# A change to a kernel

A Trainium2 kernel in Tile. Each change is traced through the code before it is run; then its result is given, and at the end why.

## The inputs

From the reference program:

~~~python
D_MODEL = 1024
BATCH = 1
SEQ = 1024
DEPTH = 1
N_MIXERS = 2
N_HYENA_LAYERS = (DEPTH + N_MIXERS - 1) // N_MIXERS
N_NA_LAYERS = DEPTH // N_MIXERS
GRID_W = 64
RMS_EPS = 1e-6
HY_SHORT_CONV = 3
HY_EMB_DIM = 33
HY_N_BANDS = (HY_EMB_DIM - 1) // 2
HY_FILTER_WIDTH = 64
HY_FAST_DECAY_PCT = 0.3
HY_SLOW_DECAY_PCT = 1.5
HY_DECAY_TARGET = 1e-2
NA_HEADS = 16
NA_HEAD_DIM = D_MODEL // NA_HEADS
NA_KH = 8
NA_KW = 16
FFN_HIDDEN = -(-8 * D_MODEL // (3 * 256)) * 256
kernel_name = "hybrid_hyena_natten_encoder"
_drawn_inputs = setup_inputs
def setup_inputs(seed: int = 0) -> dict:
    key = jax.random.key(seed)
    ks = iter(jax.random.split(key, 40))
    nrm = lambda shape, scale: scale * jax.random.normal(next(ks), shape, jnp.float32)
    D, F, NH, NN = D_MODEL, FFN_HIDDEN, N_HYENA_LAYERS, N_NA_LAYERS
    base_decay = jnp.abs(jnp.linspace(math.log(HY_DECAY_TARGET) / HY_SLOW_DECAY_PCT,
                                      math.log(HY_DECAY_TARGET) / HY_FAST_DECAY_PCT, D, dtype=jnp.float32))
    return {
        "x": nrm((BATCH, SEQ, D), 1.0),
        "norm_mix": 1.0 + nrm((DEPTH, D), 0.02),
        "norm_ffn": 1.0 + nrm((DEPTH, D), 0.02),
        "norm_final": 1.0 + nrm((D,), 0.02),
        "hy_w_in": nrm((NH, D, 3 * D), D ** -0.5),
        "hy_b_in": nrm((NH, 3 * D), 0.02),
        "hy_conv_w": nrm((NH, HY_SHORT_CONV, 3 * D), HY_SHORT_CONV ** -0.5),
        "hy_conv_b": nrm((NH, 3 * D), 0.02),
        "hy_f_w1": nrm((NH, HY_EMB_DIM, HY_FILTER_WIDTH), HY_EMB_DIM ** -0.5),
        "hy_f_b1": nrm((NH, HY_FILTER_WIDTH), 0.02),
        "hy_f_w2": nrm((NH, HY_FILTER_WIDTH, HY_FILTER_WIDTH), HY_FILTER_WIDTH ** -0.5),
        "hy_f_b2": nrm((NH, HY_FILTER_WIDTH), 0.02),
        "hy_f_w3": nrm((NH, HY_FILTER_WIDTH, HY_FILTER_WIDTH), HY_FILTER_WIDTH ** -0.5),
        "hy_f_b3": nrm((NH, HY_FILTER_WIDTH), 0.02),
        "hy_f_freq": 1.0 + nrm((NH, HY_FILTER_WIDTH), 0.02),
        "hy_f_wout": nrm((NH, HY_FILTER_WIDTH, 2 * D), HY_FILTER_WIDTH ** -0.5),
        "hy_decay": base_decay * (1.0 + nrm((NH, 2, D), 0.05)),
        "hy_skip": nrm((NH, D), 0.5),
        "hy_w_out": nrm((NH, D, D), D ** -0.5),
        "hy_b_out": nrm((NH, D), 0.02),
        "na_w_qkv": nrm((NN, D, 3 * D), D ** -0.5),
        "na_b_qkv": nrm((NN, 3 * D), 0.02),
        "na_rpb": nrm((NN, NA_HEADS, 2 * NA_KH - 1, 2 * NA_KW - 1), 0.02),
        "na_w_o": nrm((NN, D, D), D ** -0.5),
        "na_b_o": nrm((NN, D), 0.02),
        "ffn_w_gate": nrm((DEPTH, D, F), D ** -0.5),
        "ffn_w_up": nrm((DEPTH, D, F), D ** -0.5),
        "ffn_w_down": nrm((DEPTH, F, D), F ** -0.5),
    }
def setup_inputs(seed=0):
    import zlib
    import numpy as np
    out = dict(_drawn_inputs(seed))
    spreads = {}
    factors = {'norm_mix': 3.148,
     'norm_ffn': 12.898,
     'norm_final': 8.961,
     'hy_b_in': 3.52,
     'hy_conv_b': 3.364,
     'hy_f_b1': 8.0,
     'hy_f_b2': 8.0,
     'hy_f_b3': 8.0,
     'hy_f_freq': 8.0,
     'hy_decay': 3.354,
     'hy_b_out': 22.552}
    for name, (base, spread) in spreads.items():
        noise = np.random.default_rng([zlib.crc32(name.encode()), seed]).standard_normal(out[name].shape)
        drawn = base * np.exp(spread * noise) if base else spread * noise
        out[name] = __import__('jax').numpy.asarray(drawn.astype(out[name].dtype))
    for name, factor in factors.items():
        out[name] = (out[name] * factor).astype(out[name].dtype)
    return out
~~~

## The kernel

This version passes the check below.

~~~python
from contextlib import ExitStack
import numpy as np
import concourse.bass as bass
import concourse.tile as tile
from concourse import mybir
from concourse.masks import make_identity
from concourse._compat import with_exitstack
F32 = mybir.dt.float32
F32R = mybir.dt.float32r
AF = mybir.ActivationFunctionType
ALU = mybir.AluOpType
AX = mybir.AxisListType
D = 1024
L = 1024
F = 2816
P = 128
NB = 8
TCKW = dict(schedule_with_timeline_sim=True)
POS = (0, 1, 3, 6, 4, 5, 7, 2)
KAPPA = float(np.sqrt(0.5))
EPS = 1e-6
MAGIC = 12582912.0
INV2PI = float(np.float32(1.0 / (2.0 * np.pi)))
PI_IN = float(np.nextafter(np.float32(np.pi), np.float32(0)))
def _two_pi_parts():
    c1 = np.float32(6.28125)
    rest = 2.0 * np.pi - float(c1)
    c2 = np.float32(np.round(rest * 2.0**21) / 2.0**21)
    c3 = np.float32(rest - float(c2))
    return float(c1), float(c2), float(c3)
def constants():
    m = np.arange(P)
    j = np.arange(NB)
    k = np.arange(P)
    n = NB * m[:, None] + j[None, :]
    num = (2 * k + 1)[None, None, :] * n[:, :, None]
    ang = np.pi * (num % 4096) / 2048.0
    c, s = np.cos(ang), np.sin(ang)
    fwd = np.stack([c, -s, s], axis=1).astype(np.float32)
    ct = np.transpose(c, (2, 1, 0)) / 1024.0
    st = np.transpose(s, (2, 1, 0)) / 1024.0
    inv = np.stack([ct, -st], axis=1).astype(np.float32)
    f32 = np.float32
    t = (np.arange(L, dtype=f32) / f32(L - 1)).astype(f32)
    w = (f32(2.0 * np.pi) * np.arange(L, dtype=f32) / f32(L)).astype(f32)
    b0, b1 = f32(1e-4), f32(15.0)
    step = (np.arange(16, dtype=f32) / f32(15)).astype(f32)
    bands = (b0 * (f32(1.0) - step) + b1 * step).astype(f32)
    bands[-1] = b1
    bw = (bands[None, :] * w[:, None]).astype(f32).astype(np.float64)
    feat = np.concatenate([t[:, None], np.cos(bw), -np.sin(bw)], axis=1).astype(f32)
    order = (NB * m[None, :] + j[:, None]).reshape(-1)
    fp = feat[order].T
    feat2 = np.concatenate([fp[:, :512], fp[:, 512:]], axis=0)
    negt = -t[n]
    return {
        "fwd": np.ascontiguousarray(fwd),
        "inv": np.ascontiguousarray(inv),
        "feat": np.ascontiguousarray(feat2),
        "negt": np.ascontiguousarray(negt),
    }
@with_exitstack
def hyena_ffn_kernel(ctx: ExitStack, tc: tile.TileContext, a: dict, out: bass.AP):
    nc = tc.nc
    V, S, G, T = nc.vector, nc.scalar, nc.gpsimd, nc.tensor
    xv = a["x"][0].rearrange("(m j) d -> m j d", j=NB)
    ov = out[0].rearrange("(m j) d -> m j d", j=NB)
    TERMS = ((0, 0), (0, 1), (1, 0))
    sb = ctx.enter_context(tc.tile_pool(name="sb", bufs=1))
    ps = ctx.enter_context(tc.tile_pool(name="ps", bufs=2, space=bass.MemoryType.PSUM))
    def mm_psum(name):
        return ps.tile([P, 1024], F32, tag="mm", name=name)
    def cv_psum(name):
        return ps.tile([P, 1024], F32, tag="cv", name=name)
    def slot(tag, name, shape=(1024,), dt=F32):
        return sb.tile([P, *shape], dt, tag=tag, name=name)
    def small(name, *shape, tag=None, bufs=1, dt=F32):
        return sb.tile([P, *shape], dt, tag=tag or name, name=name, bufs=bufs)
    def load(dst, src):
        return nc.sync.dma_start(dst, src).ins
    def split(hi, lo, src, eng=None):
        S.copy(hi, src)
        (eng or V).tensor_tensor(lo, src, hi.bitcast(F32), ALU.subtract)
    u2 = [
        [slot(f"u{part}{th}", f"u{part}{th}", (NB, 512), F32R) for th in range(2)]
        for part in "hl"
    ]
    def gemm(pt, w, k, first, last, halves=(0, 1)):
        for ti, (wi, ui) in enumerate(TERMS):
            for h in halves:
                T.matmul(
                    pt[:, h * 512 : (h + 1) * 512],
                    w[wi],
                    u2[ui][h][:, k, :],
                    start=first and ti == 0,
                    stop=last and ti == len(TERMS) - 1,
                )
    def split_dma(hi, lo, src):
        S.copy(hi, src)
        S.activation(lo, hi.bitcast(F32), AF.Copy, scale=-1.0)
        return G.dma_start(lo.bitcast(F32), src, accum_op=ALU.add).ins
    def split_y(i, src, eng=None):
        for th in range(2):
            split(u2[0][th][:, i, :], u2[1][th][:, i, :], src[:, th * 512 : (th + 1) * 512], eng)
    ident = small("ident", P)
    make_identity(nc, ident)
    ones = small("ones", 1)
    V.memset(ones, 1.0)
    warm = small("warm", 1)
    S.sqrt(warm, ones)
    def rstd_of(ss, n, nm):
        w = small(nm, 4 * n, tag=f"rs{n}", bufs=2)
        sc, rt, r0, q = (w[:, i * n : (i + 1) * n] for i in range(4))
        V.tensor_scalar(sc, ss, 1.0 / D, EPS, ALU.mult, ALU.add)
        S.sqrt(rt, sc)
        V.reciprocal(r0, rt)
        V.scalar_tensor_tensor(q, sc, -0.5, r0, ALU.mult, ALU.mult)
        V.tensor_tensor(q, q, r0, ALU.mult)
        V.scalar_tensor_tensor(r0, q, 1.5, r0, ALU.add, ALU.mult)
        return r0
    def norm_transpose(xt, gb, rs, j, xn):
        V.scalar_tensor_tensor(xn, xt, rs, gb, ALU.mult, ALU.mult)
        pt = cv_psum(f"tp{j}")
        for k in range(NB):
            T.transpose(pt[:, k * P : (k + 1) * P], xn[:, k * P : (k + 1) * P], ident)
        th, js = j // 4, slice(j % 4 * P, (j % 4 + 1) * P)
        split(u2[0][th][:, :, js], u2[1][th][:, :, js], pt.rearrange("p (k m) -> p k m", k=NB))
    def twice(src):
        n, w = src.shape
        return src.rearrange("n (o w) -> n o w", o=1).broadcast_to([n, 2, w])
    c1, c2, c3 = _two_pi_parts()
    w_count = [0]
    w_add = {}
    def load_w_in(n, tag="wt"):
        wt = slot(tag, f"wt{n}", (NB, P))
        load(wt, a["hy_w_in"][0][:, n * P : (n + 1) * P].rearrange("(k p) c -> p k c", p=P))
        q = w_count[0] % 2
        w_count[0] += 1
        whl = slot(f"whl{q}", f"whl{n}", (2, NB, P), F32R)
        w_add[n] = split_dma(whl[:, 0], whl[:, 1], wt)
        return whl[:, 0], whl[:, 1]
    def inproj_part(pt, w, halves):
        for k in range(NB):
            gemm(pt, [x[:, k, :] for x in w], k, k == 0, k == NB - 1, halves)
    def inproj(n, w):
        pt = mm_psum(f"z{n}")
        inproj_part(pt, w, (0, 1))
        return pt
    cols = small("cols", 120)
    cols2 = small("cols2", 12)
    beta = small("beta", 24)
    edge = small("edge", 24, 2)
    negt = small("negt", NB)
    sums = small("sums", NB)
    hs = slot("hs", "hs", dt=F32R)
    fwd01 = slot("fwd01", "fwd01", (2, NB, P))
    fwd = [fwd01[:, 0], fwd01[:, 1], slot("fwd2", "fwd2", (NB, P))]
    inv = slot("inv", "inv", (2, NB, P))
    mc = slot("ct_g", "mc")
    feat, w1, w2 = mc[0:66, 0:512], mc[0:66, 512:640], mc[:, 640:768]
    w3 = mc[:, 768:1024].rearrange("p (h c) -> p h c", h=2)
    rr = slot("ct_d", "rr")
    r1, r2 = rr[0:120, 0:128], rr[0:12, 128:256]
    G.memset(mc[:, 512:1024], 0.0)
    small_loads = []
    for i, nm in enumerate(("hy_f_freq", "hy_f_b1", "hy_f_b2", "hy_f_b3")):
        small_loads.append((r2[i : i + 1, :].rearrange("n (o w) -> n o w", o=2), twice(a[nm])))
    small_loads.append((r2[4:12, :], a["hy_skip"][0].rearrange("(n p) -> n p", p=P)))
    small_loads.append((feat, a["feat"]))
    for h in range(2):
        c = slice(h * 64, (h + 1) * 64)
        small_loads.append((w1[h * 33 : (h + 1) * 33, c], a["hy_f_w1"][0]))
    for h in range(2):
        c = slice(h * 64, (h + 1) * 64)
        small_loads.append((w2[c, c], a["hy_f_w2"][0]))
    for h in range(2):
        c = slice(h * 64, (h + 1) * 64)
        small_loads.append(
            (w3[c, h, :].rearrange("n (o w) -> n o w", o=2), twice(a["hy_f_w3"][0]))
        )
    small_loads.append((r1[0:24, :], a["hy_b_in"][0].rearrange("(n p) -> n p", p=P)))
    small_loads.append((r1[24:96, :], a["hy_conv_w"][0].rearrange("w (n p) -> (w n) p", p=P)))
    small_loads.append((r1[96:120, :], a["hy_conv_b"][0].rearrange("(n p) -> n p", p=P)))
    small_loads.append((negt, a["negt"]))
    gmix = slot("x0", "gmix")
    xs = []
    for jp in range(4):
        xt = slot(("gg0", "gg1", "ss", "cr")[jp], f"xt{jp}", (2, 1024))
        for q in range(2):
            load(xt[:, q], xv[:, 2 * jp + q, :])
            xs.append(xt[:, q])
            for _ in range(2):
                if small_loads:
                    load(*small_loads.pop(0))
            if jp == 0 and q == 0:
                load(gmix, a["norm_mix"].partition_broadcast(P)[:, 0, :])
    w_v0 = load_w_in(16)
    w_x0 = load_w_in(8, "vz")
    while small_loads:
        load(*small_loads.pop(0))
    for i in range(3):
        load(fwd[i], a["fwd"][:, i])
    load(inv, a["inv"])
    p_v0 = mm_psum("z16")
    p_x0 = mm_psum("z8")
    ark = slot("ab_d", "ark", (2, 1024))
    hnn = slot("ab_g", "hnn", (2, 1024))
    def norm1(j):
        junk = slot("sT", f"jk{j}")
        S.activation(junk, xs[j], AF.Square, accum_out=sums[:, j : j + 1])
        rs = rstd_of(sums[:, j : j + 1], 1, f"ra{j}")
        norm_transpose(xs[j], gmix, rs, j, slot(("s0", "s1", "hs", "xz", "hw", "s0", "s1", "hs")[j], f"xn{j}"))
    def params():
        pc = cv_psum("pc")
        T.transpose(pc[:, 0:12], r2, ident[0:12, 0:12])
        T.transpose(pc[:, 512:632], r1, ident[0:120, 0:120])
        V.tensor_copy(cols2, pc[:, 0:12])
        V.tensor_copy(cols, pc[:, 512:632])
        bi, cw = cols[:, 0:24], [cols[:, 24 + 24 * i : 48 + 24 * i] for i in range(3)]
        V.tensor_tensor(beta, cw[0], cw[1], ALU.add)
        V.tensor_tensor(beta, beta, cw[2], ALU.add)
        V.tensor_tensor(beta, beta, bi, ALU.mult)
        V.tensor_tensor(beta, beta, cols[:, 96:120], ALU.add)
        V.scalar_tensor_tensor(edge[:, :, 0], cw[0], -1.0, bi, ALU.mult, ALU.mult)
        V.scalar_tensor_tensor(edge[:, :, 1], cw[2], -1.0, bi, ALU.mult, ALU.mult)
    def mlp(li):
        n = 1024 if li == 2 else 512
        hin = (feat, hnn[:, 0, 0:512], hnn[:, 1, 0:512])[li]
        pm = cv_psum(f"pmlp{li}")
        if li < 2:
            T.matmul(pm[:, 0:512], w1 if li == 0 else w2, hin, start=True, stop=True)
        else:
            for h in range(2):
                T.matmul(pm[:, h * 512 : (h + 1) * 512], w3[:, h, :], hin, start=True, stop=True)
        ar, kq = ark[:, 0, 0:n], ark[:, 1, 0:n]
        V.tensor_scalar(
            ar, pm[:, 0:n], cols2[:, li + 1 : li + 2], cols2[:, 0:1], ALU.add, ALU.mult
        )
        V.tensor_scalar(kq, ar, INV2PI, MAGIC, ALU.mult, ALU.add)
        V.tensor_scalar(kq, kq, MAGIC, None, ALU.subtract)
        for cc in (c1, c2, c3):
            V.scalar_tensor_tensor(ar, kq, -cc, ar, ALU.mult, ALU.add)
        V.tensor_scalar(ar, ar, PI_IN, -PI_IN, ALU.min, ALU.max)
        hn = (hnn[:, 0, 0:512], hnn[:, 1, 0:512], hnn[:, 0, :])[li]
        S.activation(hn, ar, AF.Sin)
        if li == 2:
            S.copy(hs, hn)
            V.tensor_tensor(hs[64:128], hn[64:128], hs[64:128].bitcast(F32), ALU.subtract)
    for j in range(NB):
        norm1(j)
    inproj_part(p_v0, w_v0, (0,))
    params()
    mlp(0)
    inproj_part(p_x0, w_x0, (0,))
    mlp(1)
    inproj_part(p_v0, w_v0, (1,))
    mlp(2)
    inproj_part(p_x0, w_x0, (1,))
    yd = ctx.enter_context(tc.tile_pool(name="yd", bufs=1, space=bass.MemoryType.DRAM))
    xb = yd.tile([P, NB, 1024], F32, tag="xb", name="xb")
    def x_plus_bias(j, first):
        with tc.issue_after(first):
            load(xb[:, j], xv[:, j, :])
        G.dma_start(xb[:, j], a["hy_b_out"].partition_broadcast(P)[:, 0, :], accum_op=ALU.add)
    ydram = [yd.tile([P, 1024], F32, tag=f"yd{i}", name=f"yd{i}") for i in range(NB - 2)]
    def short_conv(pt, z, n):
        w0, w1_, w2_ = (cols[:, 24 + 24 * i + n : 25 + 24 * i + n] for i in range(3))
        S.activation(z, pt, AF.Identity, bias=beta[:, n : n + 1], scale=w1_)
        for o, i, w in (
            (z[:, 128:1024], pt[:, 0:896], w0),
            (z[:, 0:896], pt[:, 128:1024], w2_),
            (z[:, 1:128], pt[:, 896:1023], w0),
            (z[:, 896:1023], pt[:, 1:128], w2_),
        ):
            V.scalar_tensor_tensor(o, i, w, o, ALU.mult, ALU.add)
        V.tensor_tensor(z[:, 0:1024:1023], z[:, 0:1024:1023], edge[:, n, :], ALU.add)
    def short_conv_dma(pt, z, n):
        w0, w1_, w2_ = (cols[:, 24 + 24 * i + n : 25 + 24 * i + n] for i in range(3))
        taps = slot("gg1", f"taps{n}", (2, 1024))
        S.activation(z, pt, AF.Identity, bias=beta[:, n : n + 1], scale=w1_)
        S.activation(taps[:, 0, 128:1024], pt[:, 0:896], AF.Copy, scale=w0)
        S.activation(taps[:, 0, 1:128], pt[:, 896:1023], AF.Copy, scale=w0)
        S.copy(taps[:, 0, 0:1], edge[:, n, 0:1])
        G.dma_start(z, taps[:, 0], accum_op=ALU.add)
        S.activation(taps[:, 1, 0:896], pt[:, 128:1024], AF.Copy, scale=w2_)
        S.activation(taps[:, 1, 896:1023], pt[:, 1:128], AF.Copy, scale=w2_)
        S.copy(taps[:, 1, 1023:1024], edge[:, n, 1:2])
        return taps
    def second_tap(z, taps, behind):
        with tc.issue_after(behind):
            G.dma_start(z, taps[:, 1], accum_op=ALU.add)
    def ab_tiles(which, nm):
        ab = slot(which, nm + "ab", (2, 2, 4, P))
        return ab[:, 0], ab[:, 1]
    def butterfly(av, bv, o, nm, packed=False, ct_tag="ct_d"):
        E = V
        a23 = av[:, :, 3:1:-1] if packed else av[:, :, 2:4]
        b2, b3 = (3, 2) if packed else (2, 3)
        om, op_ = (ALU.add, ALU.subtract) if packed else (ALU.subtract, ALU.add)
        of = o.rearrange("p r q c -> p (r q) c")
        af = av.rearrange("p r q c -> p (r q) c")
        bf = bv.rearrange("p r q c -> p (r q) c")
        ct = slot(ct_tag, nm + "ct", (8, P))
        cc = ct[:, 0:4].rearrange("p (r q) c -> p r q c", r=2)
        uu, vv = ct[:, 4:6], ct[:, 6:8]
        E.tensor_tensor(cc, av[:, :, 0:2], a23, ALU.add)
        E.tensor_tensor(a23, av[:, :, 0:2], a23, ALU.subtract)
        E.tensor_tensor(uu, bv[:, :, 1], bv[:, :, b3], om)
        E.tensor_tensor(vv, bv[:, :, 1], bv[:, :, b3], op_)
        b2s = bv[:, ::-1, b2]
        E.tensor_tensor(af[:, 0:6:5], bv[:, :, 0], b2s, ALU.add)
        E.tensor_tensor(af[:, 1:5:3], bv[:, :, 0], b2s, ALU.subtract)
        E.tensor_tensor(bf[:, 0:6:5], uu, vv[:, ::-1], ALU.add)
        E.tensor_tensor(bf[:, 1:5:3], uu, vv[:, ::-1], ALU.subtract)
        E.tensor_tensor(o[:, :, 0], cc[:, :, 0], cc[:, :, 1], ALU.add)
        E.tensor_tensor(o[:, :, 4], cc[:, :, 0], cc[:, :, 1], ALU.subtract)
        d0, d1 = (3, 2) if packed else (2, 3)
        d1s = av[:, ::-1, d1]
        E.tensor_tensor(of[:, 3:16:12], av[:, :, d0], d1s, ALU.add)
        E.tensor_tensor(of[:, 7:12:4], av[:, :, d0], d1s, ALU.subtract)
        for q, kap in ((1, KAPPA), (5, -KAPPA)):
            V.scalar_tensor_tensor(
                o[:, :, q : q + 2], bv[:, :, 0:2], kap, av[:, :, 0:2], ALU.mult, ALU.add
            )
    def from_psum(pts, which, o, nm):
        av, bv = ab_tiles(which, nm)
        for r in range(2):
            ar, br = (t[:, r].rearrange("p j c -> p (j c)") for t in (av, bv))
            S.copy(br, pts[r][:, 512:1024])
            V.tensor_tensor(ar, pts[r][:, 0:512], br, ALU.add)
            V.tensor_tensor(br, pts[r][:, 0:512], br, ALU.subtract)
        butterfly(av, bv, o, nm, ct_tag="ct_" + which[-1])
    last_load = [None]
    last_window = [None]
    def filter_g(i):
        c = slice(i * P, (i + 1) * P)
        fw = small(f"fw{i}", 2, P, tag="fw")
        dc = small(f"dc{i}", 2, P, tag="dc", bufs=2)
        src = a["hy_f_wout"][0].rearrange("k (h d) -> k h d", h=2)[:, :, c]
        load(fw[0:64], src)
        load(fw[64:128], src)
        last_load[0] = load(dc, a["hy_decay"][0][:, c].partition_broadcast(P))
        fwh = small(f"fwh{i}", 2, P, tag="fwh", bufs=2, dt=F32R)
        fwl = small(f"fwl{i}", 2, P, tag="fwl", bufs=2, dt=F32R)
        split(fwh, fwl, fw)
        S.activation(dc, dc, AF.Abs)
        hw = slot("hw", f"hw{i}", (NB, 2, P))
        for j in range(NB):
            S.activation(hw[:, j], dc, AF.Exp, scale=negt[:, j : j + 1])
        for hf in range(2):
            pt = cv_psum(f"ph{i}_{hf}")
            for jj in range(4):
                j = 4 * hf + jj
                o = pt[:, jj * 256 : (jj + 1) * 256]
                js = slice(j * P, (j + 1) * P)
                T.matmul(o, hs[:, js], fwh, start=True, stop=False)
                T.matmul(o, hs[:, js], fwl, start=False, stop=True)
            hv = hw[:, 4 * hf : 4 * hf + 4].rearrange("p j h c -> p (j h c)")
            last_window[0] = V.tensor_tensor(hv, pt, hv, ALU.mult).ins
        V.memset(hw[0:1, 0, 1, :], 0.0)
        pts = []
        for r in range(2):
            pt = cv_psum(f"pg{i}_{r}")
            for j in range(NB):
                jj = (NB - j) % NB
                o = pt[:, j * P : (j + 1) * P]
                T.matmul(o, fwd[r][:, j, :], hw[:, j, 0, :], start=True, stop=False)
                T.matmul(o, fwd[2 * r][:, jj, :], hw[:, jj, 1, :], start=False, stop=True)
            pts.append(pt)
        gg = slot("gg0", f"gg{i}", (2, NB, P))
        from_psum(pts, "ab_g", gg, f"g{i}")
        hv = hw.rearrange("p j h c -> p (j h c)")
        S.activation(hv, hv, AF.Abs)
        l1 = small(f"l1{i}", P, tag="l1", bufs=2)
        V.tensor_tensor(hv[:, 0:1024], hv[:, 0:1024], hv[:, 1024:2048], ALU.add)
        V.tensor_tensor(hv[:, 0:512], hv[:, 0:512], hv[:, 512:1024], ALU.add)
        V.tensor_tensor(hv[:, 0:256], hv[:, 0:256], hv[:, 256:512], ALU.add)
        V.tensor_tensor(l1, hv[:, 0:128], hv[:, 128:256], ALU.add)
        return gg, l1
    def forward(i, s):
        pst = cv_psum(f"pst{i}")
        for j in range(NB):
            T.transpose(pst[:, j * P : (j + 1) * P], s[:, j * P : (j + 1) * P], ident)
        sT = slot("sT", f"sT{i}", (NB, P))
        S.copy(sT.rearrange("p j c -> p (j c)"), pst)
        pts = []
        for r in range(2):
            pt = cv_psum(f"pp{i}_{r}")
            for j in range(NB):
                T.matmul(
                    pt[:, j * P : (j + 1) * P], fwd[r][:, j, :], sT[:, j, :], start=True, stop=True
                )
            pts.append(pt)
        ss = slot("ss" if i < NB - 1 else "hw", f"ss{i}", (2, NB, P))
        from_psum(pts, "ab_d", ss, f"s{i}")
        return ss
    def pointwise(i, ss, gg):
        cr = slot("cr" if i < NB - 1 else "ss", f"cr{i}", (2, NB, P))
        V.tensor_tensor(cr, ss[:, 0:1].broadcast_to([P, 2, NB, P]), gg[:, ::-1], ALU.mult)
        V.tensor_tensor(ss[:, 0], ss[:, 1], gg[:, 0], ALU.mult)
        V.scalar_tensor_tensor(ss[:, 1], ss[:, 1], -1.0, gg[:, 1], ALU.mult, ALU.mult)
        if i < NB - 1:
            for r in range(2):
                G.dma_start(cr[:, r], ss[:, r], accum_op=ALU.add)
        else:
            V.tensor_tensor(cr, cr, ss, ALU.add)
        return cr
    def inverse(i, ss):
        av, bv = ab_tiles("ab_d", f"y{i}")
        V.tensor_tensor(av, ss[:, :, 0:4], ss[:, :, 4:8], ALU.add)
        V.tensor_tensor(bv, ss[:, :, 0:4], ss[:, :, 4:8], ALU.subtract)
        vv = slot("cr" if i < NB - 1 else "ss", f"vv{i}", (2, NB, P))
        butterfly(av, bv, vv, f"y{i}", packed=True)
        return vv
    def finish(i, vv, s, l1):
        pn = cv_psum(f"pn{i}")
        T.matmul(pn[:, 0:1], l1, ones, start=True, stop=True)
        rn = small(f"rn{i}", 1, tag="rn", bufs=2)
        V.reciprocal(rn, pn[:, 0:1])
        py = cv_psum(f"py{i}")
        for j in range(NB):
            o = py[:, j * P : (j + 1) * P]
            T.matmul(o, vv[:, 1, POS[j], :], inv[:, 0, j, :], start=True, stop=False)
            T.matmul(o, vv[:, 0, POS[j], :], inv[:, 1, j, :], start=False, stop=True)
        S.activation(s, s, AF.Copy, scale=cols2[:, 4 + i : 5 + i])
        V.scalar_tensor_tensor(s, py, rn, s, ALU.mult, ALU.add)
    def gated(i, s, x0):
        V.tensor_tensor(x0, s, x0, ALU.mult)
        if i < NB - 2:
            load(ydram[i], x0)
        else:
            split_y(i, x0)
    def v_and_x1(b, pv, px, behind, before=None):
        vz = slot("vz", f"vz{b}")
        taps = short_conv_dma(pv, vz, 16 + b)
        second_tap(vz, taps, behind())
        xz = slot("xz", f"xz{b}")
        short_conv(px() if callable(px) else px, xz, 8 + b)
        if before:
            before()
        s = slot(f"s{b % 2}", f"sig{b}")
        V.tensor_tensor(s, vz, xz, ALU.mult)
        return s
    ws = {17: load_w_in(17)}
    s = v_and_x1(0, p_v0, p_x0, lambda: w_add[17])
    gg, l1 = filter_g(0)
    ss = forward(0, s)
    ss = pointwise(0, ss, gg)
    gg, l1n = filter_g(1)
    with tc.issue_after(last_window[0]):
        vv = inverse(0, ss)
    pending = None
    for b in range(1, NB):
        i = b - 1
        last = b == NB - 1
        pv = inproj(16 + b, ws[16 + b])
        ws[8 + b] = load_w_in(8 + b)
        def behind():
            ws[i] = load_w_in(i)
            return w_add[i]
        def px():
            return inproj(8 + b, ws[8 + b])
        s1 = v_and_x1(b, pv, px, behind, (lambda: gated(*pending)) if pending else None)
        if 1 <= i <= 4:
            x_plus_bias(2 * i - 2, last_load[0])
            x_plus_bias(2 * i - 1, last_load[0])
        if last:
            vv = inverse(i, ss)
            ss1 = forward(b, s1)
            ss1 = pointwise(b, ss1, gg)
            vv1 = inverse(b, ss1)
        nxt = i + 1 if last else 16 + b + 1
        ws[nxt] = load_w_in(nxt)
        x0 = slot("x0", f"x0{i}")
        second_tap(x0, short_conv_dma(inproj(i, ws[i]), x0, i), w_add[nxt])
        if not last:
            ss1 = forward(b, s1)
            finish(i, vv, s, l1)
            pending = (i, s, x0)
            ss1 = pointwise(b, ss1, gg)
            l1 = l1n
            if b + 1 < NB:
                gg, l1n = filter_g(b + 1)
            if b < NB - 2:
                with tc.issue_after(last_window[0]):
                    vv = inverse(b, ss1)
        else:
            x0_last = slot("vz", f"x0{b}")
            short_conv(inproj(b, ws[b]), x0_last, b)
            finish(i, vv, s, l1)
            gated(i, s, x0)
            vv, l1 = vv1, l1n
        ss, s = ss1, s1
    wo = a["hy_w_out"][0].rearrange("(k p) d -> p k d", p=P)
    wo_slots = (("ab_g", "gg0", "fwd01", "cr"), ("gg1", "hw", "ab_d", "ss"))
    wos = [[], []]
    raw_count = [0]
    def load_wo(h, q):
        raw = slot(("wt", "whl0")[raw_count[0] % 2], f"wo{h}{q}", (2, 512))
        raw_count[0] += 1
        load(raw, wo[:, 2 * q : 2 * q + 2, h * 512 : (h + 1) * 512])
        hl = slot(wo_slots[h][q], f"wohl{h}{q}", (2, 2, 512), F32R)
        (split if h == 0 and q == 0 else split_dma)(hl[:, 0], hl[:, 1], raw)
        wos[h].append((hl[:, 0], hl[:, 1]))
    def reload_y(k):
        yr = slot(("hs", "fwd2", "xz", "whl1", "ct_g", "sT")[k], f"yr{k}")
        load(yr, ydram[k])
        if k in (0, 1, 3):
            split_y(k, yr)
        else:
            for th in range(2):
                split_dma(u2[0][th][:, k, :], u2[1][th][:, k, :], yr[:, th * 512 : (th + 1) * 512])
    PAIRS = [(j, j + 4) for j in range(4)]
    po = [mm_psum("po00"), mm_psum("po01"), cv_psum("po02")]
    load_wo(0, 0)
    reload_y(0)
    reload_y(1)
    load_wo(0, 1)
    reload_y(2)
    reload_y(3)
    load_wo(0, 2)
    reload_y(4)
    reload_y(5)
    load_wo(0, 3)
    finish(NB - 1, vv, s, l1)
    gated(NB - 1, s, x0_last)
    po.append(cv_psum("po03"))
    x1_tags = ("x0", "s0", "xz", "sT", "ct_g", "ct_d", "s1", "vz")
    x1 = []
    for j in range(NB):
        t = slot(x1_tags[j], f"x1{j}")
        load(t, xb[:, j])
        x1.append(t)
    for q in range(4):
        load_wo(1, q)
    gffn = slot("fwd2", "gffn")
    load(gffn, a["norm_ffn"].partition_broadcast(P)[:, 0, :])
    NF = F // P
    NP = NF // 2
    HD = [yd.tile([P, NP, 512], F32, tag=f"hd{i}", name=f"hd{i}") for i in range(7)]
    X1D = [yd.tile([P, 1024], F32, tag=f"xd{j}", name=f"xd{j}") for j in range(NB)]
    wg, wu, wd = a["ffn_w_gate"][0], a["ffn_w_up"][0], a["ffn_w_down"][0]
    def store(dst, src):
        G.dma_start(dst, src)
    def out_mm(o, h, j, k):
        th, m = divmod(j, 4)
        for ti, (yi, wi) in enumerate(TERMS):
            T.matmul(
                o,
                u2[yi][th][:, k, m * P : (m + 1) * P],
                wos[h][k // 2][wi][:, k % 2, :],
                start=(k == 0 and ti == 0),
                stop=(k == NB - 1 and ti == len(TERMS) - 1),
            )
    sq2a = small("sq2", NB, 2)
    sq2 = [sq2a[:, j] for j in range(NB)]
    def x1_half(j, h, o):
        c = slice(h * 512, (h + 1) * 512)
        V.tensor_tensor(x1[j][:, c], x1[j][:, c], o, ALU.add)
        S.activation(
            slot("junk", f"jq{j}{h}", (512,)), x1[j][:, c], AF.Square, accum_out=sq2[j][:, h : h + 1]
        )
        load(X1D[j][:, c], x1[j][:, c])
    for m in range(4):
        for k in range(NB):
            for q, j in enumerate(PAIRS[m]):
                out_mm(po[m][:, q * 512 : (q + 1) * 512], 0, j, k)
        for q, j in enumerate(PAIRS[m]):
            x1_half(j, 0, po[m][:, q * 512 : (q + 1) * 512])
            V.tensor_scalar(sq2[j][:, 0:1], sq2[j][:, 0:1], 1.0 / D, EPS, ALU.mult, ALU.add)
    tops = {}
    def t_op(nm, hi_tag, lo_tags):
        hi = slot(hi_tag, f"{nm}h", (4, 512), F32R)
        if len(lo_tags) == 1:
            lo = [slot(lo_tags[0], f"{nm}l", (4, 512), F32R)]
        else:
            lo = [slot(t, f"{nm}l{i}", (2, 512), F32R) for i, t in enumerate(lo_tags)]
        tops[nm] = (hi, lo)
    def normed(j):
        w = small(f"rq{j}", 4, tag="rs1", bufs=2)
        sc, rt, r0, q = (w[:, i : i + 1] for i in range(4))
        V.scalar_tensor_tensor(sc, sq2[j][:, 1:2], 1.0 / D, sq2[j][:, 0:1], ALU.mult, ALU.add)
        S.sqrt(rt, sc)
        V.reciprocal(r0, rt)
        V.scalar_tensor_tensor(q, sc, -0.5, r0, ALU.mult, ALU.mult)
        V.tensor_tensor(q, q, r0, ALU.mult)
        V.scalar_tensor_tensor(r0, q, 1.5, r0, ALU.add, ALU.mult)
        for h in range(2):
            d = x1[j][:, h * 512 : (h + 1) * 512]
            V.scalar_tensor_tensor(d, d, r0, gffn[:, h * 512 : (h + 1) * 512], ALU.mult, ALU.mult)
    def turned(j):
        pt = cv_psum(f"tp{j}")
        for k in range(NB):
            T.transpose(pt[:, k * P : (k + 1) * P], x1[j][:, k * P : (k + 1) * P], ident)
        return pt.rearrange("p (k m) -> p k m", k=NB)
    def cols_of(m):
        return slice(m * P, (m + 1) * P)
    def top_left(m, pt):
        ms = cols_of(m)
        S.copy(u2[0][0][:, :, ms], pt)
        S.copy(x1[m].rearrange("p (k m) -> p k m", k=NB), pt)
        V.tensor_tensor(u2[1][0][:, :, ms], pt, u2[0][0][:, :, ms].bitcast(F32), ALU.subtract)
    def top_sums(m, pt):
        ms = cols_of(m)
        if m < 3:
            tt = slot("inv", f"tt{m}", (4, 4, P))
            t3, t2, t1, t4 = (tt[:, i] for i in range(4))
        else:
            ta, tb = slot("s1", "tta", (2, 4, P)), slot("xz", "ttb", (2, 4, P))
            t3, t2, t1, t4 = ta[:, 0], ta[:, 1], tb[:, 0], tb[:, 1]
        left = x1[m].rearrange("p (i k m) -> p i k m", i=2, k=4)
        b12, b22 = pt[:, 0:4], pt[:, 4:8]
        def part(nm, src, eng):
            hi, lo = tops[nm]
            S.copy(hi[:, :, ms], src)
            n = 4 // len(lo)
            for x, l in enumerate(lo):
                ks = slice(x * n, (x + 1) * n)
                eng.tensor_tensor(l[:, :, ms], src[:, ks], hi[:, ks, ms].bitcast(F32), ALU.subtract)
        def first():
            S.copy(t3, b12)
            V.tensor_tensor(t1, b12, left[:, 0], ALU.subtract)
        def rest():
            V.tensor_tensor(t2, b22, t1, ALU.subtract)
            V.tensor_tensor(t3, b22, t3, ALU.subtract)
            part("T2", t2, V)
            V.tensor_tensor(t4, left[:, 1], t2, ALU.subtract)
            part("T3", t3, G)
            part("T1", t1, G)
            split(u2[0][1][:, 0:4, ms], u2[1][1][:, 0:4, ms], t4, G)
            split(u2[0][1][:, 4:8, ms], u2[1][1][:, 4:8, ms], b22)
        return first, rest
    def b_op(nm):
        if nm in tops:
            hi, lo = tops[nm]
            n = 4 // len(lo)
            return lambda k: (hi[:, k, :], lo[k // n][:, k % n, :])
        th, k0 = {"B11": (0, 0), "B21": (0, 4), "B22": (1, 4), "T4": (1, 0)}[nm]
        return lambda k: (u2[0][th][:, k0 + k, :], u2[1][th][:, k0 + k, :])
    OPS = ("sT", "fwd2", "vz", "s1", "xz")
    RAW = ("x0", "ct_g", "s0", "ct_d")
    n_op, n_raw, n_unit = [0], [0], [0]
    def w_op(nm, src):
        t = slot(OPS[n_op[0] % len(OPS)], nm, (2, 4, P), F32R)
        n_op[0] += 1
        split(t[:, 0], t[:, 1], src)
        return t
    class Unit:
        def __init__(u, i, w, nm):
            u.nm = f"{nm}{i}"
            raw = []
            for kh in range(2):
                r = slot(RAW[n_raw[0] % 4], f"{nm}r{i}{kh}", (4, 256))
                n_raw[0] += 1
                load(
                    r,
                    w[kh * 512 : (kh + 1) * 512, i * 256 : (i + 1) * 256].rearrange(
                        "(k p) f -> p k f", p=P
                    ),
                )
                raw.append(r)
            u.a11, u.a21 = raw[0][:, :, 0:P], raw[0][:, :, P : 2 * P]
            u.a12, u.a22 = raw[1][:, :, 0:P], raw[1][:, :, P : 2 * P]
        def begin(u):
            n = n_unit[0] % 2
            n_unit[0] += 1
            u.s = slot(("ab_d", "ss")[n], f"{u.nm}s", (4, 4, P))
            u.uu = slot(("gg1", "hw")[n], f"{u.nm}u", (3, 512))
            ab, u.dc = mm_psum(f"{u.nm}ab"), cv_psum(f"{u.nm}dc")
            u.pa, u.pb, u.pd, u.pc = ab[:, 0:512], ab[:, 512:1024], u.dc[:, 0:512], u.dc[:, 512:1024]
        def product(u, pt, x, src, bn, first, t=None):
            t = w_op(f"{u.nm}{x}", src) if t is None else t
            b = b_op(bn)
            for k in range(4):
                for ti, (wi, ui) in enumerate(TERMS):
                    T.matmul(
                        pt,
                        t[:, wi, k, :],
                        b(k)[ui],
                        start=first and k == 0 and ti == 0,
                        stop=k == 3 and ti == len(TERMS) - 1,
                        skip_group_check=not first,
                    )
        def p1(u, t=None):
            u.product(u.pa, "a", u.a11, "B11", True, t)
        def p1_out(u):
            S.copy(u.uu[:, 0], u.pa)
        def p2(u, t=None):
            u.product(u.pa, "b", u.a12, "B21", False, t)
        def sums(u, eng):
            eng.tensor_tensor(u.s[:, 0], u.a21, u.a22, ALU.add)
            eng.tensor_tensor(u.s[:, 1], u.s[:, 0], u.a11, ALU.subtract)
        def sum3(u):
            V.tensor_tensor(u.s[:, 2], u.a11, u.a21, ALU.subtract)
        def sum4(u):
            V.tensor_tensor(u.s[:, 3], u.a12, u.s[:, 1], ALU.subtract)
        def middle(u, early=False):
            t = u.early if early else {}
            u.product(u.pb, "f", u.s[:, 1], "T2", True, t.get("f"))
            V.tensor_tensor(u.uu[:, 1], u.uu[:, 0], u.pb, ALU.add)
            if not early:
                u.sum3()
            u.product(u.pc, "g", u.s[:, 2], "T3", True, t.get("g"))
            V.tensor_tensor(u.uu[:, 2], u.uu[:, 1], u.pc, ALU.add)
            u.product(u.pd, "e", u.s[:, 0], "T1", True, t.get("e"))
        def end(u, out, early=False):
            if not early:
                u.sum4()
            V.tensor_tensor(out[:, 2], u.uu[:, 2], u.pd, ALU.add)
            u.product(u.pc, "d", u.a22, "T4", False)
            u.product(u.pd, "c", u.s[:, 3], "B22", False)
            u2b = u.uu[:, 1:2].broadcast_to([P, 2, 512])
            V.tensor_tensor(out[:, 0:2], u2b, u.dc.rearrange("p (q c) -> p q c", q=2), ALU.add)
    def w_early(t, src, eng=G):
        split(t[:, 0], t[:, 1], src, eng)
        return t
    seq = (0, 4, 1, 5, 2, 3, 6, 7)
    turns = {}
    def turn(j):
        turns[j] = turned(j)
    def post(j):
        if j < 4:
            top_left(j, turns[j])
        else:
            for f in top_sums(j % 4, turns[j]):
                f()
    with tc.manual_schedule(
        engines={mybir.EngineType.PE, mybir.EngineType.DVE, mybir.EngineType.Activation}
    ):
        for n, j in enumerate(seq):
            if n % 2 == 0:
                pt = mm_psum(f"po1{n}")
            o = pt[:, n % 2 * 512 : (n % 2 + 1) * 512]
            for k in range(NB):
                out_mm(o, 1, j, k)
            if n == 1:
                t_op("T1", "ab_g", ("gg0",))
                t_op("T2", "cr", ("fwd01",))
                t_op("T3", "whl1", ("hs", "wt"))
            if 1 <= n <= 6:
                turn(seq[n - 1])
            x1_half(j, 1, o)
            if n == 6:
                post(3)
            normed(j)
            if 1 <= n <= 5:
                post(seq[n - 1])
            if n == 5:
                ug, uu_ = Unit(0, wg, "wg"), Unit(0, wu, "wu")
            if n == 6:
                pre = slot("whl0", "pre", (2, 2, 4, P), F32R)
                for x, u in enumerate((ug, uu_)):
                    w_early(pre[:, x], u.a11)
        ug.begin()
        uu_.begin()
        ug.sums(G)
        ug.p1(pre[:, 0])
        turn(6)
        pg = w_early(slot("fwd2", "pg", (2, 4, P), F32R), ug.a12, V)
        ug.p1_out()
        uu_.p1(pre[:, 1])
        post(6)
        turn(7)
        uu_.p1_out()
        ug.p2(pg)
        pu = w_early(slot("vz", "pu", (2, 4, P), F32R), uu_.a12, V)
        post(7)
        uu_.p2(pu)
        ug.early = {"f": w_op("wg0f", ug.s[:, 1])}
        ug.sum3()
        ug.early["g"] = w_op("wg0g", ug.s[:, 2])
        ug.early["e"] = w_op("wg0e", ug.s[:, 0])
        ug.sum4()
        uu_.sums(V)
        uu_.sum3()
        uu_.sum4()
        uu_.early = {}
    held = []
    def pair(i, ug=None, uu_=None):
        put = store if i < NP - 1 else lambda *x: held.append(x)
        g = slot("inv", f"g{i}", (4, 512))
        early = ug is not None
        if not early:
            ug = Unit(i, wg, "wg")
            ug.begin()
            ug.p1()
            ug.p1_out()
            ug.sums(V)
            ug.middle()
            ug.p2()
        else:
            ug.middle(True)
        S.activation(g[:, 0], ug.pa, AF.Silu)
        ug.end(g[:, 1:4], early)
        S.activation(g[:, 1:4], g[:, 1:4], AF.Silu)
        if not early:
            uu_ = Unit(i, wu, "wu")
            uu_.begin()
            uu_.p1()
            uu_.p1_out()
            uu_.sums(V)
            uu_.middle()
            uu_.p2()
        else:
            uu_.middle(True)
        uc = slot("whl0", f"uc{i}", (3, 512))
        V.tensor_tensor(g[:, 0], g[:, 0], uu_.pa, ALU.mult)
        uu_.end(uc, early)
        V.tensor_tensor(g[:, 1:4], g[:, 1:4], uc, ALU.mult)
        a11, a21, a12, a22 = (g[:, q] for q in range(4))
        sx = slot("whl0", f"sx{i}", (3, 512))
        put(HD[0][:, i, :], a11)
        put(HD[1][:, i, :], a12)
        put(HD[3][:, i, :], a22)
        V.tensor_tensor(sx[:, 0], a21, a22, ALU.add)
        V.tensor_tensor(a21, a11, a21, ALU.subtract)
        V.tensor_tensor(sx[:, 1], sx[:, 0], a11, ALU.subtract)
        V.tensor_tensor(sx[:, 2], a12, sx[:, 1], ALU.subtract)
        put(HD[4][:, i, :], sx[:, 0])
        put(HD[5][:, i, :], sx[:, 1])
        put(HD[6][:, i, :], a21)
        put(HD[2][:, i, :], sx[:, 2])
    ctx.enter_context(tc.manual_schedule(engines={mybir.EngineType.SP}))
    for i in range(NP):
        pair(i, *((ug, uu_) if i == 0 else ()))
    wds = []
    for t, n in (
        ("cr", 1), ("fwd01", 1), ("whl1", 1), ("ab_g", 1), ("gg0", 1), ("uh0", 2), ("ul0", 2), ("uh1", 2),
    ):
        tl = slot(t, f"wd{len(wds)}", (n, 4, 512))
        wds += [tl[:, q] for q in range(n)]
    B11, B12, B21, B22 = range(4)
    def load_quad(x, i):
        f, d = divmod(x, 2)
        load(wds[i][:, x], wd[i * 256 + f * P : i * 256 + (f + 1) * P, d * 512 : (d + 1) * 512])
    y1t = slot("ul1", "y1t", (4, 1024))
    y1 = [y1t[:, j] for j in range(4)]
    def load_y1(r, c):
        for q in range(4):
            j, cs = 4 * r + q, slice(c * 512, (c + 1) * 512)
            load(y1[j][:, cs], X1D[j][:, cs])
    for i in range(NP):
        load_quad(B11, i)
        if i == 4:
            load(*held.pop(0))
    for x in held:
        load(*x)
    for i in range(NP):
        load_quad(B12, i)
        if i == 3:
            load_y1(0, 0)
    SETS = (
        (("gg1",), ("ab_d",)),
        (("hw",), ("ss",)),
        (("inv",), ("whl0",)),
        (("x0", "ct_g"), ("s0", "ct_d")),
    )
    HRAW = ("hs", "wt", "sT", "fwd2")
    n_b = [0]
    BATCH = [(i, min(2, NP - i)) for i in range(0, NP, 2)]
    def hi_lo(tags, nm):
        if len(tags) == 1:
            t = slot(tags[0], nm, (2, 2, 512), F32R)
            return t[:, 0], t[:, 1]
        return tuple(slot(t, nm + t, (2, 512), F32R) for t in tags)
    def operands(nm, hx, wsrc, i, n):
        b = n_b[0]
        n_b[0] += 1
        c = (0, 3)[b] if b < 2 else (b - 1) % 3
        hr = slot(HRAW[b % len(HRAW)], f"hr{nm}{i}", (2, 512))
        store(hr[:, 0:n], HD[hx][:, i : i + n, :])
        ho = hi_lo(SETS[c][0], f"ho{nm}{i}")
        split(ho[0][:, 0:n], ho[1][:, 0:n], hr[:, 0:n])
        wo_ = hi_lo(SETS[c][1], f"wo{nm}{i}")
        for q in range(n):
            split(wo_[0][:, q], wo_[1][:, q], wsrc(i + q))
        return ho, wo_
    def mms(pt, ho, wo_, q, n, fresh, first, last):
        for x in range(n):
            for ti, (hi_, wi) in enumerate(TERMS):
                T.matmul(
                    pt,
                    ho[hi_][:, x, q * P : (q + 1) * P],
                    wo_[wi][:, x, :],
                    start=fresh and first and x == 0 and ti == 0,
                    stop=last and x == n - 1 and ti == len(TERMS) - 1,
                    skip_group_check=not fresh,
                )
    def product2(nm, banks, hx, wsrc, fresh, done, held=0):
        late = len(BATCH) - held
        for bi, (i, n) in enumerate(BATCH[:late]):
            ho, wo_ = operands(nm, hx, wsrc, i, n)
            for q in range(4):
                mms(banks[q], ho, wo_, q, n, fresh, bi == 0, bi == len(BATCH) - 1)
        rest = [(operands(nm, hx, wsrc, i, n), n) for i, n in BATCH[late:]]
        for q in range(4):
            for x, ((ho, wo_), n) in enumerate(rest):
                mms(banks[q], ho, wo_, q, n, fresh, False, x == len(rest) - 1)
            done(q)
    def four(fn, nm):
        ts = [fn(f"{nm}{x}") for x in range(2)]
        return [ts[q // 2][:, q % 2 * 512 : (q % 2 + 1) * 512] for q in range(4)]
    def add(dst, x, y):
        V.tensor_tensor(dst, x, y, ALU.add)
    def into(banks, r, c, then=None):
        def done(q):
            d = y1[4 * r + q][:, c * 512 : (c + 1) * 512]
            add(d, d, banks[q])
            if then:
                then(q)
        return done
    def wq(x):
        return lambda i: wds[i][:, x]
    def less(dst, x, y):
        def src(i):
            w = wds[i]
            V.tensor_tensor(w[:, dst], w[:, x], w[:, y], ALU.subtract)
            return w[:, dst]
        return src
    sqs = small("sqs", 8)
    def square(j, c, e):
        S.activation(
            slot("junk", f"jf{j}{c}", (512,)), y1[j][:, c * 512 : (c + 1) * 512], AF.Square, accum_out=e
        )
    def right(j):
        e, d = sqs[:, j : j + 1], y1[j][:, 512:1024]
        square(j, 1, e)
        V.tensor_scalar(e, e, 1.0 / D, EPS, ALU.mult, ALU.add)
        V.tensor_tensor(d, d, gfin[:, 512:1024], ALU.mult)
    def scale(j):
        w = small(f"rf{j}", 5, tag="rsf", bufs=2)
        e, sc, rt, r0, q = (w[:, i : i + 1] for i in range(5))
        square(j, 0, e)
        V.scalar_tensor_tensor(sc, e, 1.0 / D, sqs[:, j : j + 1], ALU.mult, ALU.add)
        S.sqrt(rt, sc)
        V.reciprocal(r0, rt)
        V.scalar_tensor_tensor(q, sc, -0.5, r0, ALU.mult, ALU.mult)
        V.tensor_tensor(q, q, r0, ALU.mult)
        V.scalar_tensor_tensor(r0, q, 1.5, r0, ALU.add, ALU.mult)
        a, b = y1[j][:, 0:512], y1[j][:, 512:1024]
        V.scalar_tensor_tensor(a, a, r0, gfin[:, 0:512], ALU.mult, ALU.mult)
        load(ov[:, j, 0:512], a)
        S.activation(b, b, AF.Copy, scale=r0)
        load(ov[:, j, 512:1024], b)
    bx = four(mm_psum, "bx")
    product2("p1", bx, 0, wq(B11), True, into(bx, 0, 0))
    y1 += [slot(t, f"y1{4 + j}") for j, t in enumerate(("x0", "ct_g", "s0", "ct_d"))]
    for i in range(NP):
        load_quad(B22, i)
        if i == 3:
            load_y1(1, 1)
    load_y1(0, 1)
    gfin = slot("vz", "gfin")
    load(gfin, a["norm_final"].partition_broadcast(P))
    for i in range(NP):
        load_quad(B21, i)
    load_y1(1, 0)
    by = four(cv_psum, "by")
    product2("p5", by, 4, less(B12, B12, B11), True, into(by, 1, 1))
    product2("p6", bx, 5, less(B12, B22, B12), False, into(bx, 0, 1))
    product2("p3", by, 2, wq(B22), False, into(by, 0, 1, right))
    product2("p7", bx, 6, less(B11, B12, B11), False, into(bx, 1, 1, lambda q: right(4 + q)))
    by = four(cv_psum, "bz")
    product2("p2", by, 1, wq(B21), True, into(by, 0, 0, scale))
    product2("p4", bx, 3, less(B21, B21, B12), False, into(bx, 1, 0, lambda q: scale(4 + q)), 3)
_INS = [
    "x", "norm_mix", "norm_ffn", "norm_final", "hy_w_in", "hy_b_in", "hy_conv_w", "hy_conv_b",
    "hy_f_w1", "hy_f_b1", "hy_f_w2", "hy_f_b2", "hy_f_w3", "hy_f_b3", "hy_f_freq", "hy_f_wout",
    "hy_decay", "hy_skip", "hy_w_out", "hy_b_out", "ffn_w_gate", "ffn_w_up", "ffn_w_down",
]
def kernel(**inputs):
    import concourse.bacc as _bacc
    from concourse.bass_utils import run_bass_kernel_spmd as _run
    nc = _bacc.Bacc("TRN2", target_bir_lowering=False, num_devices=1)
    arrays, args = {}, {}
    data = {n: np.ascontiguousarray(inputs[n]) for n in _INS}
    data.update(constants())
    for name, arr in data.items():
        key = f"in_{name}_dram"
        arrays[key] = arr
        args[name] = nc.dram_tensor(
            key, arr.shape, mybir.dt.from_np(arr.dtype), kind="ExternalInput"
        ).ap()
    out = nc.dram_tensor("out_0_dram", (1, L, D), F32, kind="ExternalOutput").ap()
    with tile.TileContext(nc, **TCKW) as tc:
        hyena_ffn_kernel(tc, args, out)
    r = _run(nc, [arrays], core_ids=[0])
    return r.results[0]["out_0_dram"]
~~~

## The check

Each version is built for the chip and then run in the instruction-level simulator with its race detector on. The run must end, and the outputs must be finite and agree with the reference within bounds. A version can fail by a data race, a semaphore race, a deadlock, NaN or inf, wrong values, a read of memory that it has not written, or a refusal by the build. The simulator fills memory that was never written with NaN and refuses most reads of bytes that still belong to an earlier tile. Tile gives a tile its slot at its first write; tiles of one tag take their slots in the order in which the code first writes them, while other ready work may be reordered; a deadlock over slots is found when the kernel is built. The race detector takes semaphore waits and drains, with what follows from them, as order. Queue order serves between TensorE's matmuls and transposes, except in the row-tile case below; on another engine it does not order a compute instruction's write after an earlier compute instruction's read, whatever the distance. It also counts as data races, when nothing orders them, two engines on one PSUM bank and 32-partition quadrant, reads included; two matmuls from different row tiles of one tiling mode into one bank and quadrant; and two Pool instructions in which different Q7 cores both read or both write the same 16 partitions, the cores being counted from each operand's start partition. A wait on an engine's compute instruction covers its earlier compute instructions. Most reads of SBUF or PSUM bytes last written under another tensor's name are refused, padding included.

## Change 1, to the kernel above

~~~diff
--- before.py
+++ after.py
@@ -331,7 +331,6 @@
             V.tensor_tensor(br, pts[r][:, 0:512], br, ALU.subtract)
         butterfly(av, bv, o, nm, ct_tag="ct_" + which[-1])
     last_load = [None]
-    last_window = [None]
     def filter_g(i):
         c = slice(i * P, (i + 1) * P)
         fw = small(f"fw{i}", 2, P, tag="fw")
@@ -356,7 +355,7 @@
                 T.matmul(o, hs[:, js], fwh, start=True, stop=False)
                 T.matmul(o, hs[:, js], fwl, start=False, stop=True)
             hv = hw[:, 4 * hf : 4 * hf + 4].rearrange("p j h c -> p (j h c)")
-            last_window[0] = V.tensor_tensor(hv, pt, hv, ALU.mult).ins
+            V.tensor_tensor(hv, pt, hv, ALU.mult)
         V.memset(hw[0:1, 0, 1, :], 0.0)
         pts = []
         for r in range(2):
@@ -399,11 +398,7 @@
         V.tensor_tensor(cr, ss[:, 0:1].broadcast_to([P, 2, NB, P]), gg[:, ::-1], ALU.mult)
         V.tensor_tensor(ss[:, 0], ss[:, 1], gg[:, 0], ALU.mult)
         V.scalar_tensor_tensor(ss[:, 1], ss[:, 1], -1.0, gg[:, 1], ALU.mult, ALU.mult)
-        if i < NB - 1:
-            for r in range(2):
-                G.dma_start(cr[:, r], ss[:, r], accum_op=ALU.add)
-        else:
-            V.tensor_tensor(cr, cr, ss, ALU.add)
+        V.tensor_tensor(cr, cr, ss, ALU.add)
         return cr
     def inverse(i, ss):
         av, bv = ab_tiles("ab_d", f"y{i}")
@@ -447,8 +442,7 @@
     ss = forward(0, s)
     ss = pointwise(0, ss, gg)
     gg, l1n = filter_g(1)
-    with tc.issue_after(last_window[0]):
-        vv = inverse(0, ss)
+    vv = inverse(0, ss)
     pending = None
     for b in range(1, NB):
         i = b - 1
@@ -472,7 +466,10 @@
         nxt = i + 1 if last else 16 + b + 1
         ws[nxt] = load_w_in(nxt)
         x0 = slot("x0", f"x0{i}")
-        second_tap(x0, short_conv_dma(inproj(i, ws[i]), x0, i), w_add[nxt])
+        if last:
+            short_conv(inproj(i, ws[i]), x0, i)
+        else:
+            second_tap(x0, short_conv_dma(inproj(i, ws[i]), x0, i), w_add[nxt])
         if not last:
             ss1 = forward(b, s1)
             finish(i, vv, s, l1)
@@ -482,8 +479,7 @@
             if b + 1 < NB:
                 gg, l1n = filter_g(b + 1)
             if b < NB - 2:
-                with tc.issue_after(last_window[0]):
-                    vv = inverse(b, ss1)
+                vv = inverse(b, ss1)
         else:
             x0_last = slot("vz", f"x0{b}")
             short_conv(inproj(b, ws[b]), x0_last, b)
@@ -492,7 +488,7 @@
             vv, l1 = vv1, l1n
         ss, s = ss1, s1
     wo = a["hy_w_out"][0].rearrange("(k p) d -> p k d", p=P)
-    wo_slots = (("ab_g", "gg0", "fwd01", "cr"), ("gg1", "hw", "ab_d", "ss"))
+    wo_slots = (("ab_g", "gg1", "fwd01", "cr"), ("gg0", "hw", "ab_d", "ss"))
     wos = [[], []]
     raw_count = [0]
     def load_wo(h, q):
~~~

### Trace

1. The diff, hunk by hunk.
 (a) `last_window = [None]` is deleted.
 (b) In `filter_g`, the assignment to `last_window[0]` goes, while the multiply of `hv` by `pt` stays.
 (c) In `pointwise`, two accumulating DMAs from `ss` into `cr` (i < 7) become one Vector add for every i. Tags `cr`, `ss`, `hw`.
 (d) `inverse(0, ss)` loses its `issue_after`. Tags `ab_d`, `cr`, `ct_d`.
 (e) In the b = 7 trip, `x06` is made by `short_conv` instead of `short_conv_dma` plus `second_tap`, so tag `gg1` loses its last taps tile.
 (f) `inverse(b, ss1)` for b = 1 to 5 loses its `issue_after`.
 (g) `wo_slots` swaps tags: `wohl01` moves from `gg0` to `gg1`, and `wohl10` moves from `gg1` to `gg0`.

2. Hunks (a), (b), (d), (f): does any line still name `last_window`? Its uses were the assignment in `filter_g` and the two `with tc.issue_after(last_window[0])` lines, and all of them go. `last_load` keeps its definition and is still set in `filter_g`. The removed edges were ordering hints on one engine. The data inputs of `inverse` (`ss`, which is the returned `cr`) are still tracked, so nothing there loses a data wait. Closed.

3. Hunk (c): is the add legal, and is the right tile complete? `cr` and `ss` are both `(2, NB, P)` F32 tiles in SBUF starting at partition 0, so the two inputs share a start quadrant. The line before, `V.scalar_tensor_tensor(ss[:, 1], ...)`, writes the second half of `ss`. The add reads both halves, and Tile places the wait for that read-after-write. The sum is the one that the two DMAs formed: `cr[:, r] += ss[:, r]`. For i = 7, `cr` sits in tag `ss` and the input in tag `hw`, as before. In-place output over an identical input range is plain elementwise. Closed with the same values.

4. Hunk (e): does `short_conv` on `x06` give what the DMA path gave? It writes z with bias and centre tap, then four shifted adds over 128:1024, 0:896, 1:128 and 896:1023, then `edge` at columns 0 and 1023 by `z[:, 0:1024:1023]`. The taps tile held the same pieces. Each Vector instruction has one PSUM tensor (`pt`) and one SBUF tensor, which is within the PSUM page's limit of one PSUM tensor input. `w_add[7]` is set by `load_w_in(7)` and merely goes unused. The last writer of `gg1` in this phase becomes `taps23` from `v_and_x1(7, ...)`. Closed.

5. Hunk (g), first half: `wohl01` in `gg1`. Its earlier tenant is `taps23`, whose last reader is `second_tap` in the b = 7 trip, ahead of `load_wo(0, 1)` in the code and independent of it. The later tenant is `u.uu = slot(("gg1", "hw")[n], ...)` in `begin`, after the `seq` loop, whereas `wohl01` is last read in the h = 0 product loop `for m in range(4)`. Sizes match: (2, 2, 512) is 8 KiB, the same as taps (2, 1024). Closed.

6. Hunk (g), second half: `wohl10` in `gg0`. The earlier tenant is `gg7`, last read in `pointwise(7)`, so getting the slot is no trouble. Who is the next tenant of `gg0`? `t_op("T1", "ab_g", ("gg0",))`, called at n = 1 of the `seq` loop, makes `T1l` of (4, 512) there. The question is whether `T1l` is first written before `wohl10` is finished with.

7. Readers of `wohl10`: `out_mm(o, 1, j, k)` reads `wos[h][k // 2][wi][:, k % 2, :]`, so k = 0 and 1 read `wos[1][0]`. The loop runs it for n = 0 to 7, all eight entries of `seq = (0, 4, 1, 5, 2, 3, 6, 7)`. The last read is at n = 7, j = 7. With one buffer, `gg0` is freed only after the n = 7 matmuls.

8. Writers of `T1l`: `post(seq[n-1])` runs for n = 1 to 5. At n = 1 it is `post(0)`, a `top_left` that writes no T operand. At n = 2 it is `post(4)`, so `top_sums(0, ...)`, whose `rest` calls `part("T1", t1, G)`: the Pool subtract writes `l[:, :, ms]`, the first write of `T1l`. That write must wait for the release of `wohl10`, hence for TensorE's n = 7 matmuls. Before the diff `gg0` held `wohl01`, read only in the h = 0 loop, so no such wait existed.

9. Does the Pool wait merely delay, or does it close a circle? Pool is not among the manual engines (PE, DVE, Activation), so it could sit blocked while others advance. The blocked subtract reads `t1` from `tt0`, tag `inv`, one buffer. The next `top_sums` is `post(5)` at n = 4 (seq[3] = 5, m = 1), which makes `tt1` on tag `inv`. Its first writes are `S.copy(t3, b12)` and `V.tensor_tensor(t1, b12, ...)`. Those must wait for `tt0` to be released, which needs the blocked Pool read of `t1`.

10. What stops behind it: Vector and Scalar are held to code order inside `manual_schedule`. After `post(5)` at n = 4 come `x1_half(3, 1, o)` and `normed(3)` at n = 5, both on Vector, so neither runs. TensorE at n = 5 can do its matmuls for j = 3 and `turn(2)`, since `normed(2)` precedes `post(5)` in trip 4, and `tp2` takes a `cv` bank pair freed by `post(1)` at n = 3. At n = 6 it does the matmuls for j = 6, then `turn(seq[5])` = `turn(3)`, which transposes `x1[3]` after `normed(3)`. That is stuck. The n = 7 matmuls come after `turn(3)` in TensorE's fixed order.

11. The circle: Pool's `T1l` write waits for TensorE n = 7; TensorE waits at `turn(3)` for Vector's `normed(3)`; Vector waits at `post(5)` for `tt0`; `tt0` waits for Pool's subtract. Could scheduling freedom break it? The PE, DVE and Activation orders are fixed by the manual block, the first write of `T1l` must precede its own use, and `wohl10`'s release depends on all of its accessors. Another Pool order does not help, because the m = 0 subtract is itself the first `T1l` write and the last piece needed for `tt0`. The circle is certain.

12. Remaining places: the other `wo` tags are unchanged. `ab_g`, `fwd01` and `cr` hold h = 0 weights and are free when T1 and T2 take them. `hw`, `ab_d` and `ss` hold h = 1 weights and are next taken by `begin` after the loop. Only `gg0` was moved onto an h = 1 weight while a T operand claims it inside the loop.

13. Weighing: the arithmetic hunks keep their values and their waits. The tag swap puts `wohl10` in the slot that `T1l` needs at n = 2, while it is read until n = 7, and the manual order on three engines makes that unsatisfiable. The forecast is a slot deadlock found when the kernel is built, before anything is simulated.

Verdict before the run: it deadlocks (chance of passing: 3 in 100).

### Result

The version deadlocked.

~~~text
DeadlockException: Deadlock detected!
Tile wur00_4251 (needed by I-4252, InstDMACopy from kernel.py::80) is waiting for a slot of tag 's0' of pool 'sb' (bufs=1); all of that tag's slots are held by x11_3637.
Tile wgr10_4652 (needed by I-4653, InstDMACopy from kernel.py::80) is waiting for a slot of tag 'x0' of pool 'sb' (bufs=1); all of that tag's slots are held by wgr00_4247.
Tile T1l_3990 (needed by I-4080, InstTensorTensor from kernel.py::615) is waiting for a slot of tag 'gg0' of pool 'sb' (bufs=1); all of that tag's slots are held by wohl10_3653.
Tile wg0s_4347 (needed by I-4355, InstTensorTensor from kernel.py::687) is waiting for a slot of tag 'ab_d' of pool 'sb' (bufs=1); all of that tag's slots are held by wohl12_3665.
Tile tt1_4181 (needed by I-4182, InstTensorCopy from kernel.py::617) is waiting for a slot of tag 'inv' of pool 'sb' (bufs=1); all of that tag's slots are held by tt0_4068.
If the tiles on a line above must be live at the same time, raise bufs= for their tag or give some of them another tag.
  line 981, in kernel: with tile.TileContext(nc, **TCKW) as tc:
~~~

## Trying a fix

Steps 6 to 11 found this. The message's `T1l_3990` line names tag `gg0`, held by `wohl10_3653`; its `tt1_4181` line names `inv`, held by `tt0_4068`. The `wo_slots` line set it off; `gg0` needs an h = 0 weight again, and `gg1` is free until `begin`.

~~~diff
--- before.py
+++ after.py
@@ -489,5 +489,5 @@
         ss, s = ss1, s1
     wo = a["hy_w_out"][0].rearrange("(k p) d -> p k d", p=P)
-    wo_slots = (("ab_g", "gg1", "fwd01", "cr"), ("gg0", "hw", "ab_d", "ss"))
+    wo_slots = (("ab_g", "gg0", "fwd01", "cr"), ("gg1", "hw", "ab_d", "ss"))
     wos = [[], []]
     raw_count = [0]
~~~

`wohl01` leaves `gg0` after the h = 0 products, before `T1l` is written. `wohl10` sits in `gg1`, whose next tenant comes from `begin`, after the n = 7 matmuls. Both tiles are 8 KiB, so space is unchanged. The deadlock stopped the build, so the Vector add in `pointwise`, the unhinted `inverse` and the `short_conv` of `x06` are still unsimulated. Their data waits come from tracked accesses, so a second fault looks unlikely. Chance of passing: 91 in 100.

The patched version passed the check.

The run confirms that restoring the `wo_slots` line cures the fault for the check; the patched version was not run on a chip. The other hunks now pass together, though none was tested alone. Given up is hunk (g), so `wohl01` again follows `gg7` in `gg0`, not `taps23` in `gg1`. Exchanging `gg0` and `gg1` consistently in `t_op`, `begin`, `wds` and `SETS` might have kept the swap; no run tested it.

## Why change 1 failed

The deciding rule is that a tag with one buffer gives a slot to its next tile only after the last use of the tile that holds it, while three engines keep code order inside `tc.manual_schedule`. The rule comes from the code and the message.

The passing kernel has the same `t_op` line. What protected it was that `gg0` held `wohl01`, whose last read is in the h = 0 loop, before `seq`.

On a chip. The build stops while the instructions are being ordered, so no program exists and nothing reaches a chip.

On a chip. The build stops while the instructions are being ordered, so no program exists and nothing reaches a chip.

The trace in hindsight. The forecast was right, and by the real cause. Steps 6 to 8 decided it, and steps 9 to 11 closed the circle. The patched version's pass agrees with steps 2 to 4 that the other hunks keep their values and waits, without testing each alone.

Two phrases are false. Step 4 says that each Vector instruction of `short_conv` has one PSUM tensor and one SBUF tensor, but its last add reads `z` and `edge`, both in SBUF; the limit of one PSUM input still holds. Step 11 calls the subtract "the last piece needed for `tt0`". In code order `split(u2[0][1][:, 0:4, ms], u2[1][1][:, 0:4, ms], t4, G)` follows it and reads `t4`, also part of `tt0`. The circle stands without that phrase.

To carry over. When a tile is given another tag, list each slot's next tenant and compare its first write with the old tile's last use. Inside a manually ordered block, follow what the waiting instruction keeps occupied, here `inv`, back to that last use.
